# A change to a kernel

A Trainium2 kernel in Tile. Each change is traced through the code before it is run; then its result is given, and at the end why.

## The inputs

From the reference program:

~~~python
D_MODEL = 1024
BATCH = 1
SEQ = 1024
DEPTH = 1
HEAD_DIM = 64
MIX_WIDTH = D_MODEL
N_FOX_HEADS = MIX_WIDTH // (2 * HEAD_DIM)
N_SWA_HEADS = MIX_WIDTH // (2 * HEAD_DIM)
N_SWA_KV_HEADS = 2
SWA_GROUP = N_SWA_HEADS // N_SWA_KV_HEADS
WINDOW = 128
Q_BLOCK = 128
ROPE_THETA = 10000.0
N_MEM = 256
N_XATTN_HEADS = 4
XATTN_HEAD_DIM = D_MODEL // N_XATTN_HEADS
N_GROUPS = 4
EXPERTS_PER_GROUP = 8
N_EXPERTS = N_GROUPS * EXPERTS_PER_GROUP
TOP_K_IN_GROUP = 2
D_EXPERT = 512
ROW_BLOCK = 128
LN_EPS = 1e-5
FOX_W = N_FOX_HEADS * HEAD_DIM
SWA_Q_W = N_SWA_HEADS * HEAD_DIM
SWA_KV_W = N_SWA_KV_HEADS * HEAD_DIM
IN_SIZES = (FOX_W, FOX_W, FOX_W, N_FOX_HEADS, SWA_Q_W, SWA_KV_W, SWA_KV_W)
IN_PROJ_W = sum(IN_SIZES)
kernel_name = 'hybrid_fox_swa_sink_hmoe_deepnorm'
~~~

The reference program's inputs, by name, type and shape:

~~~text
x: float32 [1, 1024, 1024]
mem: float32 [1, 256, 1024]
positions: int32 [1, 1024]
w_in: float32 [1, 1024, 2312]
b_forget: float32 [1, 8]
sinks: float32 [1, 8]
w_mix_out: float32 [1, 1024, 1024]
ln_mix_g: float32 [1, 1024]
ln_mix_b: float32 [1, 1024]
w_xq: float32 [1, 1024, 1024]
w_xkv: float32 [1, 1024, 2048]
w_xout: float32 [1, 1024, 1024]
ln_x_g: float32 [1, 1024]
ln_x_b: float32 [1, 1024]
w_route_group: float32 [1, 1024, 4]
b_route_group: float32 [1, 4]
w_route_expert: float32 [1, 4, 1024, 8]
b_route_expert: float32 [1, 4, 8]
w_exp_gate: float32 [1, 32, 1024, 512]
w_exp_up: float32 [1, 32, 1024, 512]
w_exp_down: float32 [1, 32, 512, 1024]
ln_ffn_g: float32 [1, 1024]
ln_ffn_b: float32 [1, 1024]
~~~

## The kernel

This version passes the check below. Parts that the changes do not touch are left out, as marked.

~~~python
import math
from contextlib import ExitStack
import numpy as np
import concourse.bass as bass
import concourse.tile as tile
from concourse import mybir
from concourse._compat import with_exitstack
F32 = mybir.dt.float32
F32R = mybir.dt.float32r
BF16 = mybir.dt.bfloat16
I32 = mybir.dt.int32
U32 = mybir.dt.uint32
AF = mybir.ActivationFunctionType
OP = mybir.AluOpType
AX = mybir.AxisListType
P = 128
T = 1024
NT = T // P
D = 1024
ND = D // P
NEXP = 32
DE = 512
NEG = -1.0e30
ALPHA = 2.0 ** 0.25
EPS = 1e-5
SLOTS = 46
WSLOTS = 27
CAPE = 1024
FAR = 1 << 20
def f(ap):
    return ap.bitcast(F32)
def MANUAL(tc):
    return None
@with_exitstack
def layer(ctx, tc, xT, x, memT, pos, wqk, wv, wf, wsq, wskv, b_forget, sinks, w_out, g1, b1,
          wxkv, wxqT, wxo, g2, b2, wr, br, wgu, wd, g3, b3, invf, out, dbg=None):
    nc = tc.nc
    consts = ctx.enter_context(tc.tile_pool(name="consts", bufs=1))
    sm = ctx.enter_context(tc.tile_pool(name="small", bufs=2))
    ps = ctx.enter_context(tc.tile_pool(name="ps", bufs=1, space=bass.MemoryType.PSUM))
    dr = ctx.enter_context(tc.tile_pool(name="dr", bufs=1, space=bass.MemoryType.DRAM))
    pools = ExitStack()
    s4p = pools.enter_context(tc.tile_pool(name="s4", bufs=SLOTS))
    man = MANUAL(tc)
    if man is not None:
        ctx.enter_context(man)
    def s4(name, shape=(P, 1024), dt=F32):
        return s4p.tile(list(shape), dt, tag="s4", name=name)
    def pw1(name, shape=(P, 512), dt=F32):
        return ps.tile(list(shape), dt, tag="w", name=name, bufs=4)
    def pS(name, shape=(P, 1024)):
        return ps.tile(list(shape), F32, tag="S", name=name, bufs=2)
    pav = pw1
    mm = nc.tensor.matmul
    def split(raw, hi, lo):
        nc.scalar.activation(hi, raw, AF.Copy)
        nc.vector.tensor_sub(lo, raw, f(hi))
    def mm3(o, ah, al, bh, bl, st, sp):
        mm(o, ah, bh, start=st, stop=False, skip_group_check=True)
        mm(o, ah, bl, start=False, stop=False, skip_group_check=True)
        mm(o, al, bh, start=False, stop=sp, skip_group_check=True)
    class Stream:
        def __init__(self, name, srcs, shape, ahead=2):
            self.name, self.srcs, self.shape, self.ahead = name, srcs, list(shape), ahead
            self.raw, self.hl = {}, {}
            self.nl = self.ns = 0
        def load(self, n):
            while self.nl < min(n, len(self.srcs)):
                r = s4(self.name + "r", self.shape)
                nc.sync.dma_start(r, self.srcs[self.nl])
                self.raw[self.nl] = r
                self.nl += 1
        def split(self, n):
            self.load(n)
            while self.ns < min(n, len(self.srcs)):
                hi, lo = s4(self.name + "h", self.shape, F32R), s4(self.name + "l", self.shape, F32R)
                split(self.raw.pop(self.ns), hi, lo)
                self.hl[self.ns] = (hi, lo)
                self.ns += 1
        def get(self, i, pre=1):
            self.split(i + 1)
            self.load(i + 1 + self.ahead)
            self.split(i + 1 + pre)
            return self.hl.pop(i)
    def weave(main, fill):
        for want in main:
            got = 0.0
            while got < want:
                c = next(fill, None)
                if c is None:
                    break
                got += c
    def drain(g):
        for _ in g:
            pass
    def bcast(name, src, pool=None, n=D):
        v_ = s4(name, (P, n)) if pool is None else pool.tile([P, n], F32, name=name)
        nc.gpsimd.dma_start(v_, bass.AP(tensor=src.tensor, offset=src.offset, ap=[[0, P], [1, n]]))
        return v_
    oT_d = dr.tile([NT, P, ND, P], F32, name="oT_d")
    h1_d = dr.tile([T, D], F32, name="h1_d")
    h2_d = dr.tile([T, D], F32, name="h2_d")
    c_d = dr.tile([8, T], F32, name="c_d")
    xr, kvr = [], []
    wf_sb = consts.tile([P, ND, 32], F32, name="wf_sb")
# ... lines 106 to 115 left out
    bf_sb = consts.tile([8, 1], F32, name="bf_sb")
    nc.gpsimd.dma_start(bf_sb, b_forget)
    jp = consts.tile([P, P], I32, name="jp")
    nc.gpsimd.iota(jp, pattern=[[1, P]], base=0, channel_multiplier=-1)
    identF = consts.tile([P, P], F32, name="identF")
    nc.vector.tensor_scalar(identF, jp, 0.0, None, op0=OP.is_equal)
    identR = consts.tile([P, P], F32R, name="identR")
    nc.vector.tensor_copy(identR, identF)
    identB = consts.tile([P, P], BF16, name="identB")
    nc.vector.tensor_copy(identB, identF)
    low = consts.tile([P, P], BF16, name="low")
    nc.vector.tensor_scalar(low, jp, 0.0, None, op0=OP.is_gt)
    onesB = consts.tile([P, P], BF16, name="onesB")
    nc.vector.memset(onesB, 1.0)
    maskW = consts.tile([P, 2, 256], BF16, name="maskW")
    mask0 = consts.tile([P, 2, 256], BF16, name="mask0")
# ... lines 132 to 136 left out
    causal = consts.tile([P, P], BF16, name="causal")
    nc.vector.tensor_scalar(causal, jp, 0.0, -NEG, op0=OP.is_gt, op1=OP.mult)
    sel = consts.tile([P, 8], F32, name="sel")
# ... lines 140 to 142 left out
    SQ = Stream("wsq", [wsq[2 * a:2 * a + 2].rearrange("k p c -> p k c") for a in range(4)], (P, 2, 512))
    WV = Stream("wv", [wv[h, 4 * a:4 * a + 4].rearrange("k p c -> p k c") for h in range(2) for a in range(2)],
                (P, 4, 256))
    QK = Stream("wqk", [wqk[i] for i in range(8)], (P, 8, P))
    WK = Stream("wk", [wxkv[c] for c in range(8)], (P, 8, P))
    WO = Stream("wo", [w_out[k] for k in range(ND)], (P, 1024))
    XQ = Stream("wxq", [wxqT[c] for c in range(8)], (P, 1024))
    WVm = Stream("wvm", [wxkv[8 + c] for c in range(8)], (P, 8, P))
    XO = Stream("wxo", [wxo[c] for c in range(8)], (P, 1024))
    ME = [Stream("mem", [memT[4 * a:4 * a + 4].rearrange("k p m -> p k m") for a in range(2)], (P, 4, 256))
          for _ in range(2)]
    KV = [pS("pkv", (P, 4, 256)) for _ in range(2)]
    pf = [pw1("pf") for _ in range(2)]
    xh, xl, wk_h, wk_l = [], [], [], []
# ... lines 157 to 182 left out
    cs_ = s4("cs_", (P, 2, NT, 32))
    cosT, sinT = cs_[:, 0], cs_[:, 1]
    if True:
        rt = s4("rt", (P, 4, NT, 32))
        pi = consts.tile([P, NT], I32, name="pi")
        nc.gpsimd.dma_start(pi, pos)
        pf_ = consts.tile([P, NT], F32, name="pf_")
        nc.vector.tensor_copy(pf_, pi)
        iv = consts.tile([P, 32], F32, name="iv")
        nc.gpsimd.dma_start(iv, bass.AP(tensor=invf.tensor, offset=invf.offset, ap=[[0, P], [1, 32]]))
# ... lines 193 to 213 left out
    nsink = consts.tile([P, 8], F32, name="nsink")
    sinkB = consts.tile([P, 8], F32, name="sinkB")
    nc.gpsimd.dma_start(sinkB, bass.AP(tensor=sinks.tensor, offset=sinks.offset, ap=[[0, P], [1, 8]]))
# ... lines 217 to 219 left out
    KH = [s4("KH", dt=F32R) for _ in range(2)]
    KL = [s4("KL", dt=F32R) for _ in range(2)]
    Vs = s4("Vs", (P, NT, P))
    def rope_(o, z, n, t):
        t2 = s4("t2", (P, n, 2, 32))
        z4 = z.rearrange("p (h a d) -> p h a d", a=2, d=32)
        o4 = o.rearrange("p (h a d) -> p h a d", a=2, d=32)
        cb = cosT[:, t, None, :].to_broadcast([P, 2 * n, 32])
        sb = sinT[:, t, None, :].to_broadcast([P, n, 32])
        nc.vector.tensor_mul(o.rearrange("p (h d) -> p h d", d=32), z.rearrange("p (h d) -> p h d", d=32), cb)
        nc.vector.tensor_mul(t2[:, :, 0], z4[:, :, 1], sb)
        nc.vector.tensor_mul(t2[:, :, 1], z4[:, :, 0], sb)
        nc.gpsimd.tensor_sub(o4[:, :, 0], o4[:, :, 0], t2[:, :, 0])
        nc.gpsimd.tensor_add(o4[:, :, 1], o4[:, :, 1], t2[:, :, 1])
    def k_rope(t):
        src = KV[t // 4][:, t % 4]
        nc.scalar.activation(Vs[:, t, :], src[:, 128:256], AF.Copy)
        kt = sm.tile([P, P], F32, name="kt")
        rope_(kt, src[:, 0:128], 2, t)
        nk = sm.tile([P, 4, 2, 64], F32R, name="nk", tag="o2k")
        k3 = kt.rearrange("p (h d) -> p h d", d=64)
        for c in range(2):
            nc.scalar.activation(nk[:, 0:2, c], k3, AF.Copy)
            nc.vector.tensor_sub(nk[:, 2:4, c], k3, f(nk[:, 0:2, c]))
        return nk
    def k_flip(t, nk):
        ts = slice(t * P, t * P + P)
        nk2 = nk.rearrange("p h a d -> p h (a d)")
        pt = pw1("ptk", (P, 4, P), F32R)
        for a in range(4):
            nc.tensor.transpose(pt[:, a], nk2[:, a], identR)
        for g in range(2):
            nc.vector.tensor_copy(KH[g][:, ts], f(pt[:, g]))
            nc.scalar.activation(KL[g][:, ts], f(pt[:, 2 + g]), AF.Copy)
# ... lines 254 to 257 left out
        ts = slice(t * P, t * P + P)
# ... lines 259 to 269 left out
    def q_flip(t):
        n2 = qst[t].rearrange("p h a d -> p h (a d)")
        qs_t = s4("qsw", (P, 8, P), F32R)
        for b in range(2):
            pt = pw1("ptq", (P, 4, P), F32R)
            for a in range(4):
                nc.tensor.transpose(pt[:, a], n2[:, 4 * b + a], identR)
            if b:
                nc.vector.tensor_copy(qs_t[:, 4:8], f(pt))
            else:
                nc.scalar.activation(qs_t[:, 0:4], f(pt), AF.Copy)
        qst[t] = qs_t
    V = {}
    def v_proj(half, t):
        if t % 4 == 0:
            V[half, t // 4] = s4("V", (P, 4, 256))
        pv = pw1("pv", (P, 256))
        ts = slice(t * P, t * P + P)
        for k in range(ND):
            h_, l_ = WV.hl[2 * half + k // 4]
            mm3(pv, xh[k][:, ts], xl[k][:, ts], h_[:, k % 4], l_[:, k % 4], k == 0, k == ND - 1)
            yield 328
        nc.scalar.activation(V[half, t // 4][:, t % 4], pv, AF.Copy)
    def swa_main():
        st = {}
        def score(t, g):
# ... lines 296 to 299 left out
            S = pS("Ss", (P, 4, 256))
# ... lines 301 to 308 left out
        def soft1(t, g):
            S = st[t, g]
            m_ = sm.tile([P, 4], F32, name="m_")
            nc.vector.tensor_reduce(m_, S, axis=AX.X, op=OP.max, negate=True)
            nc.vector.tensor_tensor(m_, m_, nsink[:, 4 * g:4 * g + 4], op=OP.min)
            es = sm.tile([P, 4], F32, name="es")
            nc.vector.tensor_sub(es, m_, nsink[:, 4 * g:4 * g + 4])
            nc.scalar.activation(es, es, AF.Exp)
            l_ = sm.tile([P, 4], F32, name="l_")
# ... lines 318 to 322 left out
        def soft2(t, g):
            p_, l_, es = st[t, g]
            nc.vector.tensor_add(l_, l_, es)
            nc.vector.reciprocal(l_, l_)
            for j in range(4):
                nc.vector.tensor_scalar(p_[:, j], p_[:, j], l_[:, j:j + 1], None, op0=OP.mult)
        def flip(t, g):
            p_ = st[t, g][0]
            pw = s4("ptw", (P, 2, 512))
            for kb in range(2 if t else 1):
                pt = pw1("ptp", (P, 4, P))
                for j in range(4):
                    nc.tensor.transpose(pt[:, j], p_[:, j, kb * P:kb * P + P], identF)
                if kb:
                    nc.vector.tensor_copy(pw[:, kb], pt.rearrange("p a b -> p (a b)"))
                else:
                    nc.scalar.activation(pw[:, kb], pt.rearrange("p a b -> p (a b)"), AF.Copy)
            st[t, g] = pw
        def value(t):
            av = pw1("avs")
            nk = 2 if t else 1
            for kb in range(nk):
                for g in range(2):
                    mm(av[64 * g:64 * g + 64, :], Vs[:, max(t - 1, 0) + kb, 64 * g:64 * g + 64],
                       st[t, g][:, kb], start=kb == 0, stop=kb == nk - 1, skip_group_check=True)
            o_ = sm.tile([P, 4, P], F32, name="osw", tag="o2k")
            nc.scalar.activation(o_.rearrange("p a b -> p (a b)"), av, AF.Copy)
            nc.gpsimd.dma_start(oT_d[t][:, 4:8, :], o_)
# ... lines 351 to 375 left out
    def fill1():
        for t in range(2, NT):
            yield from q_proj(t)
            yield from v_proj(0, t - 2)
        QK.load(2)
        yield from v_proj(0, 6)
        yield from v_proj(0, 7)
        WV.split(4)
        for t in range(NT):
            yield from v_proj(1, t)
            if t == 3:
                QK.split(1)
# ... lines 388 to 406 left out
    def fox_proj(p, res):
        QS = []
# ... lines 409 to 422 left out
        KS = [s4("KS", (P, T), F32R) for _ in range(2)]
# ... lines 424 to 436 left out
        CB = [bcast("cB", c_d[2 * p + h, :]) for h in range(2)]
        res.append((QS, KS, K2, CB))
    def fox_main(p, QS, KS, K2, CB, scale):
        st, PT = {}, {}
        def score(i, h):
# ... lines 442 to 444 left out
            S = pS("S")
# ... lines 446 to 455 left out
            m_ = sm.tile([P, 1], F32, name="fm")
# ... lines 457 to 459 left out
            l_ = sm.tile([P, 1], F32, name="fl")
            nc.scalar.activation(p_[:, 0:n], S[:, 0:n], AF.Exp, bias=m_, scale=-1.0, accum_out=l_)
            st[i, h] = (p_, l_)
        def soft2(i, h):
            n = (i + 1) * P
            p_, l_ = st[i, h]
            nc.vector.reciprocal(l_, l_)
            nc.vector.tensor_scalar(p_[:, 0:n], p_[:, 0:n], l_, None, op0=OP.mult)
# ... lines 468 to 483 left out
        def value(i2):
# ... lines 485 to 495 left out
            o_ = sm.tile([P, 2, P], F32, name="ofx", tag="o2k")
# ... lines 497 to 538 left out
    nhalf = consts.tile([P, 1], F32, name="nhalf")
    nc.vector.memset(nhalf, -0.5)
    def norm1(y, res_, o):
        nc.vector.scalar_tensor_tensor(o, res_, ALPHA, y, op0=OP.mult, op1=OP.add)
        st6 = sm.tile([P, 2, 6], F32, name="st6")
        for a in range(2):
            nc.vector.bn_stats(st6[:, a], o[:, a * 512:a * 512 + 512])
        mv = sm.tile([P, 2], F32, name="mv")
        nc.vector.bn_aggr(mv, st6)
        rs = sm.tile([P, 1], F32, name="rs")
        nc.gpsimd.tensor_scalar(rs, mv[:, 1:2], EPS, None, op0=OP.add)
        nc.gpsimd.tensor_tensor(rs, rs, nhalf, op=OP.pow)
        return mv, rs
    def norm2(t_, mv, rs, g, b, o):
        nc.vector.scalar_tensor_tensor(t_, t_, mv[:, 0:1], g, op0=OP.subtract, op1=OP.mult)
        nc.vector.scalar_tensor_tensor(o, t_, rs, b, op0=OP.mult, op1=OP.add)
    g1v, b1v = bcast("g1v", g1), bcast("b1v", b1)
    wo = [WO.hl[k] for k in range(8)]
    raw_o, raw_x, o_hl = {}, {}, {}
    def ld_o(t):
        if t < NT:
            raw_o[t] = s4("ot", (P, ND, P))
            nc.sync.dma_start(raw_o[t], oT_d[t])
    def ld_x(t):
        if t < NT:
            raw_x[t] = s4("xt")
            nc.sync.dma_start(raw_x[t], x[t * P:t * P + P, :])
    def sp_o(t):
        if t < NT:
            a, b = s4("oh", (P, ND, P), F32R), s4("ol", (P, ND, P), F32R)
            split(raw_o.pop(t), a, b)
            o_hl[t] = (a, b)
    h1T, h1s = {}, {}
    def h1_flip(t):
        h1 = h1s.pop(t)
        a_, b_ = s4("h1h", (P, ND, P), F32R), s4("h1l", (P, ND, P), F32R)
        for n in range(2):
            pt = pw1("pth", (P, 4, P))
            for j in range(4):
                nc.tensor.transpose(pt[:, j], h1[:, (4 * n + j) * P:(4 * n + j + 1) * P], identF)
            split(pt, a_[:, 4 * n:4 * n + 4], b_[:, 4 * n:4 * n + 4])
        h1T[t] = (a_, b_)
# ... lines 581 to 607 left out
    Ah, Al = [], []
# ... lines 609 to 633 left out
    pTx, pxs = {}, {}
    def x_flip(t):
        p8 = pxs.pop(t).rearrange("p a (c b) -> p (a c) b", b=P)
        th, tl = s4("Pxh", (P, 8, P), F32R), s4("Pxl", (P, 8, P), F32R)
        for n in range(2):
            pt = pw1("ptx", (P, 4, P))
            for j in range(4):
                nc.tensor.transpose(pt[:, j], p8[:, 4 * n + j], identF)
            split(pt, th[:, 4 * n:4 * n + 4], tl[:, 4 * n:4 * n + 4])
        pTx[t] = (th, tl)
    for t in range(NT):
        a_, b_ = h1T.pop(t)
        S = pS("Sx", (P, 4, 256))
        S2 = S.rearrange("p a b -> p (a b)")
        for k in range(ND):
            for n in range(2):
                c = slice(n * 512, n * 512 + 512)
                mm3(S2[:, c], a_[:, k], b_[:, k], Ah[k][:, c], Al[k][:, c], k == 0, k == ND - 1)
            if k == 5 and t > 0:
                x_flip(t - 1)
        m_ = sm.tile([P, 4], F32, name="xm")
        nc.vector.tensor_reduce(m_, S, axis=AX.X, op=OP.max)
        nc.vector.tensor_scalar(m_, m_, -0.0625, None, op0=OP.mult)
        p_ = s4("Px", (P, 4, 256))
        l_ = sm.tile([P, 4], F32, name="xl_")
# ... lines 659 to 671 left out
    Bh, Bl = [], []
    def b_main():
        m_ = [ME[1].get(0), ME[1].get(1)]
        for h in range(4):
            vh, vl = s4("vh", (P, 2, 256), F32R), s4("vl", (P, 2, 256), F32R)
            for c in range(2):
                hi, lo = WVm.get(2 * h + c)
                if c == 0:
                    XO.load(2 * h + 2)
                pk = pw1("pvm", (P, 256))
                for k in range(ND):
                    mh, ml = m_[k // 4]
                    mm3(pk, hi[:, k], lo[:, k], mh[:, k % 4], ml[:, k % 4], k == 0, k == ND - 1)
                split(pk, vh[:, c], vl[:, c])
                yield 2600
            ws = [XO.get(2 * h, pre=1), XO.get(2 * h + 1, pre=0)]
            for mb in range(2):
                ms = slice(mb * P, mb * P + P)
                Bh.append(s4("Bh", dt=F32R))
                Bl.append(s4("Bl", dt=F32R))
                for n in range(2):
                    cs = slice(n * 512, n * 512 + 512)
                    pb = pw1("pb")
                    for c in range(2):
                        wh, wl = ws[c]
                        mm3(pb, vh[:, c, ms], vl[:, c, ms], wh[:, cs], wl[:, cs], c == 0, c == 1)
                    split(pb, Bh[2 * h + mb][:, cs], Bl[2 * h + mb][:, cs])
            yield 5200
    gb = b_main()
    next(gb)
    next(gb)
    x_flip(NT - 1)
    drain(gb)
    g2v, b2v = bcast("g2v", g2), bcast("b2v", b2)
    wr_sb = consts.tile([P, ND, 36], F32, name="wr_sb")
    nc.gpsimd.dma_start(wr_sb, wr)
    brB = bcast("brB", br, consts, 36)
    logit = consts.tile([P, NT, 36], F32, name="logit")
    i36 = consts.tile([P, 36], I32, name="i36")
    nc.gpsimd.iota(i36, pattern=[[1, 36]], base=0, channel_multiplier=0)
    desc = consts.tile([P, 36], F32, name="desc")
    nc.vector.tensor_scalar(desc, i36, -1.0, 64.0, op0=OP.mult, op1=OP.add)
    base = consts.tile([P, 36], F32, name="base")
    nc.vector.tensor_scalar(base[:, 0:4], i36[:, 0:4], 1024.0, None, op0=OP.mult)
    nc.vector.tensor_scalar(base[:, 4:36], i36[:, 4:36], -4.0, 1024.0, op0=OP.add, op1=OP.mult)
    tok = consts.tile([P, NT], I32, name="tok")
    nc.gpsimd.iota(tok, pattern=[[P, NT]], base=0, channel_multiplier=1)
    M36 = consts.tile([P, NT, 36], BF16, name="M36")
    Mc = consts.tile([P, NT + 1, 36], BF16, name="Mc")
    nc.vector.memset(Mc[:, 0], 0.0)
    prow = consts.tile([P, NT, 8], I32, name="prow")
# ... lines 723 to 725 left out
    y_d = dr.tile([2 * T, D], F32, name="y_d")
# ... lines 727 to 730 left out
    asg = consts.tile([P, NT, 2], I32, name="asg")
    for c in range(2):
        nc.gpsimd.iota(asg[:, :, c], pattern=[[2 * P, NT]], base=c, channel_multiplier=2)
    nc.vector.tensor_copy(prow[:, :, 5:7], asg)
    nc.vector.tensor_copy(prow[:, :, 0], tok)
    rec_d = dr.tile([NEXP * CAPE, 1], I32, name="rec_d")
    grec_d = dr.tile([4 * T, 8], I32, name="grec_d")
    nc.gpsimd.dma_start(rec_d.rearrange("(p c) o -> p (c o)", p=P), far[:, 0:256])
    nc.gpsimd.dma_start(grec_d.rearrange("(p c) o -> p (c o)", p=P), far[:, 0:256])
    scat = []
    def first_max(v, m, n, nt, oh):
        dsc = desc[:, None, 0:n].to_broadcast([P, nt, n])
        nc.vector.tensor_tensor(oh, v, m[:, :, None].to_broadcast([P, nt, n]), op=OP.is_equal)
        nc.vector.tensor_mul(oh, oh, dsc)
        w_ = sm.tile([P, NT], F32, name="w_")
        nc.vector.tensor_reduce(w_[:, 0:nt], oh, axis=AX.X, op=OP.max)
        nc.vector.tensor_tensor(oh, oh, w_[:, 0:nt, None].to_broadcast([P, nt, n]), op=OP.is_equal)
    def route(t0, nt):
        ts = slice(t0, t0 + nt)
        lg = logit[:, ts, 0:4]
        q_ = sm.tile([P, nt, 8], F32, name="rq")
        mg, sg, e1, e2, dx, g1_, g2_ = [q_[:, :, i] for i in range(7)]
        ex = sm.tile([P, nt, 4], F32, name="rex")
        goh = sm.tile([P, nt, 4], F32, name="goh")
        nc.vector.tensor_reduce(mg, lg, axis=AX.X, op=OP.max)
        nc.vector.tensor_sub(ex, lg, mg[:, :, None].to_broadcast([P, nt, 4]))
        nc.scalar.activation(ex, ex, AF.Exp)
        nc.vector.tensor_reduce(sg, ex, axis=AX.X, op=OP.add)
        first_max(lg, mg, 4, nt, goh)
        big = sm.tile([P, nt, 4], F32, name="big")
        nc.vector.tensor_scalar(big, goh, -NEG, NEG, op0=OP.mult, op1=OP.add)
        el = sm.tile([P, nt, 32], F32, name="el")
        for t in range(nt):
# ... lines 764 to 766 left out
        oh1 = sm.tile([P, nt, 32], F32, name="oh1")
        oh2 = sm.tile([P, nt, 32], F32, name="oh2")
        nc.vector.tensor_reduce(e1, el, axis=AX.X, op=OP.max)
        first_max(el, e1, 32, nt, oh1)
        nc.vector.scalar_tensor_tensor(el, oh1, 2.0 * NEG, el, op0=OP.mult, op1=OP.add)
        nc.vector.tensor_reduce(e2, el, axis=AX.X, op=OP.max)
# ... lines 773 to 775 left out
        nc.vector.scalar_tensor_tensor(sg, dx, 1.0, sg, op0=OP.add, op1=OP.mult)
        gates = prow[:, ts, 3:5].bitcast(F32)
        nc.vector.reciprocal(g1_, sg)
        nc.vector.tensor_mul(g2_, g1_, dx)
        nc.vector.tensor_copy(gates, q_[:, :, 5:7])
        nc.vector.tensor_copy(M36[:, ts, 0:4], goh)
        nc.vector.tensor_add(M36[:, ts, 4:36], oh1, oh2)
        pr = pav("pr", (P, nt, 36))
        for t in range(nt):
            mm(pr[:, t], low, M36[:, t0 + t], start=True, stop=False)
            mm(pr[:, t], onesB, Mc[:, t0 + t], start=False, stop=True)
            nc.vector.tensor_add(Mc[:, t0 + t + 1], Mc[:, t0 + t], M36[:, t0 + t])
        rk = sm.tile([P, nt, 36], F32, name="rk")
        nc.vector.tensor_add(rk, pr, base[:, None, :].to_broadcast([P, nt, 36]))
        pw = sm.tile([P, nt, 3], F32, name="pw")
        nc.vector.tensor_mul(goh, goh, rk[:, :, 0:4])
        nc.vector.tensor_mul(oh1, oh1, rk[:, :, 4:36])
        nc.vector.tensor_mul(oh2, oh2, rk[:, :, 4:36])
        nc.vector.tensor_reduce(pw[:, :, 0], goh, axis=AX.X, op=OP.add)
        nc.vector.tensor_reduce(pw[:, :, 1], oh1, axis=AX.X, op=OP.add)
        nc.vector.tensor_reduce(pw[:, :, 2], oh2, axis=AX.X, op=OP.add)
        nc.vector.tensor_copy(prow[:, ts, 1:3], pw[:, :, 1:3])
        gp = sm.tile([P, NT, 3], I32, name="gp")
        nc.vector.tensor_copy(gp[:, 0:nt, 0], pw[:, :, 0])
# ... lines 800 to 806 left out
        for t in range(nt):
            new = []
            for c in (1, 2):
                new.append(nc.gpsimd.indirect_dma_start(
                    out=rec_d, out_offset=bass.IndirectOffsetOnAxis(ap=prow[:, t0 + t, c:c + 1], axis=0),
                    in_=asg[:, t0 + t, c - 1:c], in_offset=None))
            new.append(nc.gpsimd.indirect_dma_start(
                out=grec_d, out_offset=bass.IndirectOffsetOnAxis(ap=gp[:, t, 0:1], axis=0),
                in_=prow[:, t0 + t, :], in_offset=None))
            for i_ in new:
                for j_ in scat:
                    tc.declare_no_dep(i_.ins, j_.ins, reason="distinct slots")
                scat.append(i_)
    WG = {}
    def ld_w(e, ks, q=None):
        if e < NEXP:
            for k in ks:
                w_ = wp.tile([P, 1024], F32, tag="w", name="wgu" if k < ND else "wd")
                (q or nc.sync).dma_start(w_, wgu[e, k * P:k * P + P].rearrange("p a c -> p (a c)") if k < ND
                                       else wd[e, (k - ND) * P:(k - ND + 1) * P])
                WG[e, k] = w_
    h2s, hrs = {}, {}
    def ld_h1(t):
        if t < NT:
            hrs[t] = s4("hr")
            nc.sync.dma_start(hrs[t], h1_d[t * P:t * P + P, :])
    def h2_flip(t):
        h2 = h2s.pop(t)
        h2T = s4("h2T", (P, ND, P))
        for n in range(2):
            pt = pw1("pt2", (P, 4, P))
            for j in range(4):
                nc.tensor.transpose(pt[:, j], h2[:, (4 * n + j) * P:(4 * n + j + 1) * P], identF)
            nc.scalar.activation(h2T[:, 4 * n:4 * n + 4], pt, AF.Copy)
        return h2T
    def h2_route(t, h2T):
        pl = pw1("pl", (P, 36))
        for k in range(ND):
            mm(pl, h2T[:, k], wr_sb[:, k], start=k == 0, stop=k == ND - 1)
        nc.vector.tensor_add(logit[:, t], pl, brB)
        route(t, 1)
    ld_h1(0)
    for t in range(NT):
        th, tl = pTx.pop(t)
        py = pS("py2")
        ld_h1(t + 1)
        for k in range(8):
            for n in range(2):
                c = slice(n * 512, n * 512 + 512)
                mm3(py[:, c], th[:, k], tl[:, k], Bh[k][:, c], Bl[k][:, c], k == 0, k == 7)
            if k == 4 and t > 0:
                h2T = h2_flip(t - 1)
            if k == 6 and t > 0:
                h2_route(t - 1, h2T)
        h2 = s4("h2")
        mv, rs = norm1(py, hrs.pop(t), h2)
        norm2(h2, mv, rs, g2v, b2v, h2)
        nc.gpsimd.dma_start(h2_d[t * P:t * P + P, :], h2)
        h2s[t] = h2
    h2_route(NT - 1, h2_flip(NT - 1))
    if dbg == "h2":
        for t in range(NT):
            d_ = s4("d_")
            nc.sync.dma_start(d_, h2_d[t * P:t * P + P, :])
            nc.sync.dma_start(out[t * P:t * P + P, :], d_)
        return
    pools.close()
    m4p = ctx.enter_context(tc.tile_pool(name="m4", bufs=1, reuse_waits="tile"))
    def m4(name, tag, bufs, shape=(P, 1024), dt=F32):
        return m4p.tile(list(shape), dt, tag=tag, name=name, bufs=bufs)
    wp = ctx.enter_context(tc.tile_pool(name="wp", bufs=WSLOTS, reuse_waits="tile"))
    g3v, b3v = bcast("g3v", g3, m4p), bcast("b3v", b3, m4p)
    pc = pw1("pc", (P, 36))
    mm(pc, onesB, Mc[:, NT], start=True, stop=True)
    cnt = consts.tile([P, 36], I32, name="cnt")
    nc.vector.tensor_copy(cnt, pc)
    cls = consts.tile([1, NEXP + 1], I32, name="cls")
    nc.vector.tensor_scalar(cls[:, 0:NEXP], cnt[0:1, 4:36], 1, 0, op0=OP.subtract, op1=OP.max)
    nc.vector.tensor_scalar(cls[:, 0:NEXP], cls[:, 0:NEXP], 2 * P - 1, None, op0=OP.min)
    nc.vector.tensor_scalar(cls[:, 0:NEXP], cls[:, 0:NEXP], 5, None, op0=OP.arith_shift_right)
    ov = sm.tile([1, 2], F32, name="ov")
    nc.vector.tensor_reduce(ov[:, 0:1], pc[0:1, 4:36], axis=AX.X, op=OP.max)
    nc.vector.tensor_reduce(ov[:, 1:2], pc[0:1, 0:3], axis=AX.X, op=OP.max)
    nc.vector.scalar_tensor_tensor(cls[:, NEXP:NEXP + 1], ov[:, 0:1], 2.0, ov[:, 1:2], op0=OP.mult, op1=OP.max)
    NK = 11
    ri = m4("ri", "r0", 6, (NEXP, 2 * P), I32)
    nc.gpsimd.dma_start(ri, rec_d.rearrange("(e c) o -> e (c o)", e=NEXP)[:, 0:2 * P])
    rs_ = m4("rs_", "r0", 6, (NEXP, 2 * P), I32)
    rf = m4("rf", "xg", 3, (NEXP, 8, P))
    rf2 = m4("rf2", "xg", 3, (NEXP, 8, P))
    kinds = {}
    def kcol(key):
        n = kinds[key] = len(kinds)
        return rf[:, n] if n < 8 else rf2[:, n - 8]
    nc.vector.tensor_scalar(rs_, ri, 1, None, op0=OP.arith_shift_right)
    for r0, n in ((0, 64), (64, 64), (P, P)):
        k_ = kcol(("t", r0))
        nc.vector.tensor_copy(k_[:, 0:n], rs_[:, r0:r0 + n])
        if n < P:
            nc.gpsimd.memset(k_[:, n:P], 0.0)
    for r0 in (0, 64, P, P + 64):
        k_ = kcol(("A", r0))
        for h in range(2):
            nc.vector.tensor_scalar(k_[:, 64 * h:64 * h + 64], ri[:, r0:r0 + 64], 2.0, float(h),
                                    op0=OP.mult, op1=OP.add)
    for r0 in (0, 64, P, P + 64):
        k_ = kcol(("B", r0))
        for h in range(4):
            nc.gpsimd.tensor_scalar(k_[:, 32 * h:32 * h + 32], ri[:, r0:r0 + 32], 4.0, float(h),
                                    op0=OP.mult, op1=OP.add)
    assert len(kinds) == NK
    pi_ = pw1("pi_", (P, NK, NEXP))
    for c in range(NK):
        nc.tensor.transpose(pi_[:, c], rf[:, c] if c < 8 else rf2[:, c - 8], identF[0:NEXP, 0:NEXP])
    idx = consts.tile([P, NK, NEXP], I32, name="idx")
    nc.vector.tensor_copy(idx, pi_)
    def ix(key, e):
        return idx[:, kinds[key], e:e + 1]
    half = consts.tile([P, 1], I32, name="half")
    nc.vector.memset(half[0:64], 0)
# ... lines 927 to 929 left out
    ET = mybir.EngineType
    def free(i_, keys):
        for k_ in keys:
            tc.declare_no_dep(i_.ins, group=k_, reason="distinct rows")
    def gather(dst, src, ix_, lim):
        return nc.gpsimd.indirect_dma_start(
            out=dst, out_offset=None, in_=src, in_offset=bass.IndirectOffsetOnAxis(ap=ix_, axis=0),
            bounds_check=lim, oob_is_err=False)
    def xp(xg, xt_, r0, n, part):
        rows = slice(r0, r0 + n)
        pt = pw1("ptg", (P, 4, n))
        for j in range(4):
            c = 4 * part + j
            nc.tensor.transpose(pt[:, j], xg[rows, c * P:c * P + P], identF[rows, rows])
        dst = xt_[:, 4 * part:4 * part + 4, rows]
        if part:
            nc.vector.tensor_copy(dst, pt)
        else:
            nc.scalar.activation(dst, pt, AF.Copy)
    class Unit:
        def __init__(self, R, e, dst):
            self.R, self.e, self.dst = R, e, dst
# ... lines 952 to 965 left out
        def flip(self):
            nb = 2 if self.R == 64 else 1
            pt = pw1("pta", (P, nb, P))
            for c in range(nb):
                nc.tensor.transpose(pt[:, c], self.a[:, c * P:c * P + P], identF)
            self.aT = m4("aT", "aT", 3, (P, nb, P))
            nc.vector.tensor_copy(self.aT, pt)
        def down(self):
# ... lines 974 to 984 left out
            nc.scalar.activation(y_, py, AF.Copy)
            i_ = nc.gpsimd.indirect_dma_start(
                out=y2 if R == 64 else y4, out_offset=bass.IndirectOffsetOnAxis(ap=self.dst, axis=0),
                in_=y_, in_offset=None, bounds_check=2 * T * n - 1, oob_is_err=False)
            free(i_, [f"y{g}" for g in range(4)] + [f"c{g}" for g in range(4) if g != e // 8])
            tc.add_to_no_dep_group(f"y{e // 8}", i_.ins)
    PEN, ACT_, DVE_, POOL = ET.PE, ET.Activation, ET.DVE, ET.Pool
    EW = [PEN, ACT_, DVE_, POOL]
    gra = m4("gra", "gra", 1, (P, 4, 8, 8), I32)
    nc.sync.dma_start(gra.rearrange("p g j c -> p g (j c)"),
                      grec_d.rearrange("(g p j) c -> p g (j c)", p=P, j=8))
    cb = {}
    def comb_res(g, j, pool=False):
        ts = [wp.tile([P, 1024], F32, tag="w", name=n) if pool else m4(n, "r0", 6) for n in ("hh", "r0", "r1")]
        gather(ts[0], h2_d, gra[:, g, j, 0:1], T - 1)
        cb[g, j] = ts
    def comb_load(g, j):
        if (g, j) not in cb:
            comb_res(g, j)
        hh, r0, r1 = cb[g, j]
        gr = gra[:, g, j]
        for r_, c in ((r0, 5), (r1, 6)):
            i_ = gather(r_, y_d, gr[:, c:c + 1], 2 * T - 1)
            free(i_, [f"y{a}" for a in range(4) if a != g])
            tc.add_to_no_dep_group(f"c{g}", i_.ins)
    def comb_wres(g, j):
        comb_res(g, j, True)
    def comb_a(g, j):
        hh, r0, r1 = cb[g, j]
        gt = gra[:, g, j, 3:5].bitcast(F32)
        nc.scalar.activation(r0, r0, AF.Copy, scale=gt[:, 0:1])
        nc.vector.scalar_tensor_tensor(r0, r1, gt[:, 1:2], r0, op0=OP.mult, op1=OP.add)
        nc.vector.scalar_tensor_tensor(r1, hh, ALPHA, r0, op0=OP.mult, op1=OP.add)
        st6 = sm.tile([P, 2, 6], F32, name="st6")
        for a in range(2):
            nc.vector.bn_stats(st6[:, a], r1[:, a * 512:a * 512 + 512])
        mv = sm.tile([P, 2], F32, name="mv")
        nc.vector.bn_aggr(mv, st6)
        cb[g, j] = hh, r1, mv
    def comb_b(g, j, again=False):
        hh, r1, mv = cb.pop((g, j))
        rs = sm.tile([P, 1], F32, name="rs")
        nc.gpsimd.tensor_scalar(rs, mv[:, 1:2], EPS, None, op0=OP.add)
        nc.gpsimd.tensor_tensor(rs, rs, nhalf, op=OP.pow)
        norm2(r1, mv, rs, g3v, b3v, hh)
        i_ = nc.gpsimd.indirect_dma_start(
            out=out, out_offset=bass.IndirectOffsetOnAxis(ap=gra[:, g, j, 0:1], axis=0),
            in_=hh, in_offset=None, bounds_check=T - 1, oob_is_err=False)
        if not again:
            free(i_, ["out"])
            tc.add_to_no_dep_group("out", i_.ins)
    def comb_ab(g, j):
        comb_a(g, j)
        comb_b(g, j)
    CE = [ET.DVE, ET.Pool, ET.Activation]
    def comb_rest(g, j0, n_g):
        for j in range(j0, 9):
            if j < 8:
                when(n_g > j * P if j > j0 else None, comb_load, g, j)
            if j > j0:
                when(n_g > (j - 1) * P if j - 1 > j0 else None, comb_ab, g, j - 1)
    def when(cond, fn, *a):
        if cond is None:
            fn(*a)
        else:
            with tc.If(cond):
                fn(*a)
    def block(e, n_e, j):
        iw = sm.tile([P, 4], I32, name="iw")
        r0 = e * CAPE + j * P
# ... lines 1055 to 1061 left out
        for u in range(2):
            iu_ = sm.tile([P, 1], I32, name="iu")
# ... lines 1064 to 1076 left out
    def overflow():
        for e in range(NEXP):
            n_e = nc.values_load(cnt[0:1, 4 + e:5 + e], engines=EW, min_val=0, max_val=T)
            with tc.If(n_e > 2 * P):
                ld_w(e, range(12), nc.gpsimd)
                for j in range(2, T // P):
                    with tc.If(n_e > j * P):
                        block(e, n_e, j)
        for g in range(4):
            n_g = nc.values_load(cnt[0:1, g:g + 1], engines=CE, min_val=0, max_val=T)
            for j in range(8):
                with tc.If(n_g > j * P):
                    comb_load(g, j)
                    comb_a(g, j)
                    comb_b(g, j, True)
    order = list(range(4))
    for g in range(3):
        for k in range(4):
            order += [8 * g + 4 + k, 8 * g + 8 + k]
    order = order[:20] + [20, 21, 24, 22, 23] + list(range(25, 32))
    assert sorted(order) == list(range(NEXP))
    xgs, xts, ns = {}, {}, {}
    def ld_g(s):
        if s < NEXP:
            e = order[s]
            ns[s] = nc.values_load(cnt[0:1, 4 + e:5 + e], engines=[POOL], min_val=0, max_val=T)
            xgs[s] = m4("xg", "xg", 3)
            gather(xgs[s][0:64], h2_d, idx[0:64, kinds["t", 0], e:e + 1], T - 1)
            with tc.If(ns[s] > 64):
                gather(xgs[s][64:128], h2_d, idx[0:64, kinds["t", 64], e:e + 1], T - 1)
    def nxt(s, part):
        if s < NEXP:
            xp(xgs[s], xts[s], 0, 64, part)
    def units(s, c):
        e = order[s]
        n = c // 2 + 1
        Rs = [64] * (n - 1) + [64 if c % 2 else 32]
        us = [Unit(R, e, ix(("A" if R == 64 else "B", 64 * i), e)) for i, R in enumerate(Rs)]
        if n > 2:
            xo_ = m4("xoT", "xoT", 1, (P, ND, P))
# ... lines 1117 to 1132 left out
    def step(s):
        e = order[s]
        if s + 1 < NEXP:
            xts[s + 1] = m4("xgT", "xgT", 2, (P, ND, P))
        xos[s] = m4("xo", "xo", 1)
        with tc.If(ns[s] > P):
            gather(xos[s], h2_d, ix(("t", P), e), T - 1)
        cl = nc.values_load(cls[0:1, e:e + 1], engines=EW, min_val=0, max_val=7)
        for c in tc.Switch({q: cl for q in EW}, 8):
            units(s, c)
    first, last, ng = {}, {}, {}
    def at(d, s, *job):
        d.setdefault(s, []).append(job)
# ... lines 1146 to 1150 left out
    for j in range(2):
        at(first, NEXP - 1, "wres", 3, j)
    def jobs(d, s):
        for kind, g, j in d.get(s, ()):
            if g not in ng:
                ng[g] = nc.values_load(cnt[0:1, g:g + 1], engines=CE, min_val=0, max_val=T)
            fn = {"load": comb_load, "wres": comb_wres, "ab": comb_ab}.get(kind)
            when(ng[g] > j * P, fn, g, j)
    ctx.enter_context(tc.manual_schedule())
    ld_g(0)
    ld_g(1)
    for s in range(3):
        ld_w(order[s], range(12))
    xts[0] = m4("xgT", "xgT", 2, (P, ND, P))
    nxt(0, 0)
    nxt(0, 1)
    for s in range(NEXP):
        ld_g(s + 2)
        jobs(first, s)
        step(s)
        if s + 3 < NEXP:
            ld_w(order[s + 3], range(12))
        if s == NEXP - 1:
            g = 3
            n_g = nc.values_load(cnt[0:1, g:g + 1], engines=CE, min_val=0, max_val=T)
# ... lines 1176 to 1180 left out
    when(n_g > 2 * P, comb_rest, g, 2, n_g)
    ov = nc.values_load(cls[0:1, NEXP:NEXP + 1], engines=EW, min_val=0, max_val=2 * T)
    with tc.If(ov > 4 * P):
        overflow()
_INVF = (10000.0 ** (-np.arange(32, dtype=np.float64) / 32)).astype(np.float32)
# ... lines 1186 to 1194 left out
    rows = [wo[:512]]
# ... lines 1196 to 1203 left out
    wgu = np.stack([a(i["w_exp_gate"])[0], a(i["w_exp_up"])[0]], axis=2)
# ... lines 1205 to 1216 left out
def kernel(**inputs):
# ... lines 1218 to 1223 left out
    for name, v in layout(inputs).items():
        v = np.ascontiguousarray(v)
        arrays[f"in_{name}_dram"] = v
        args.append(nc.dram_tensor(f"in_{name}_dram", v.shape, _mybir.dt.from_np(v.dtype), kind="ExternalInput").ap())
    out = nc.dram_tensor("out_0_dram", (1024, 1024), _mybir.dt.float32, kind="ExternalOutput").ap()
# ... lines 1229 to 1233 left out
~~~

## The check

Each version is built for the chip and then run in the instruction-level simulator with its race detector on. The run must end, and the outputs must be finite and agree with the reference within bounds. A version can fail by a data race, a semaphore race, a deadlock, NaN or inf, wrong values, a read of memory that it has not written, or a refusal by the build. The simulator fills memory that was never written with NaN and refuses most reads of bytes that still belong to an earlier tile. Tile gives a tile its slot at its first write; tiles of one tag take their slots in the order in which the code first writes them, while other ready work may be reordered; a deadlock over slots is found when the kernel is built.

## Change 1, to the kernel above

~~~diff
--- before.py
+++ after.py
@@ -23,10 +23,11 @@
 NEG = -1.0e30
 ALPHA = 2.0 ** 0.25
 EPS = 1e-5
-SLOTS = 46
-WSLOTS = 27
+SLOTS_A = 19
+SLOTS = 27
 CAPE = 1024
 FAR = 1 << 20
+LONG = {"xh", "xl", "woh", "wol", "Ah", "Al", "Bh", "Bl", "g2v", "b2v", "g1v", "b1v", "cs_", "cB"}
 def f(ap):
     return ap.bitcast(F32)
 def MANUAL(tc):
@@ -40,11 +41,14 @@
     ps = ctx.enter_context(tc.tile_pool(name="ps", bufs=1, space=bass.MemoryType.PSUM))
     dr = ctx.enter_context(tc.tile_pool(name="dr", bufs=1, space=bass.MemoryType.DRAM))
     pools = ExitStack()
-    s4p = pools.enter_context(tc.tile_pool(name="s4", bufs=SLOTS))
+    s4p = ctx.enter_context(tc.tile_pool(name="s4", bufs=SLOTS))
+    s4a = pools.enter_context(tc.tile_pool(name="s4a", bufs=SLOTS_A))
     man = MANUAL(tc)
     if man is not None:
         ctx.enter_context(man)
     def s4(name, shape=(P, 1024), dt=F32):
+        if name in LONG:
+            return s4a.tile(list(shape), dt, tag="s4a", name=name)
         return s4p.tile(list(shape), dt, tag="s4", name=name)
     def pw1(name, shape=(P, 512), dt=F32):
         return ps.tile(list(shape), dt, tag="w", name=name, bufs=4)
@@ -649,8 +653,6 @@
             for n in range(2):
                 c = slice(n * 512, n * 512 + 512)
                 mm3(S2[:, c], a_[:, k], b_[:, k], Ah[k][:, c], Al[k][:, c], k == 0, k == ND - 1)
-            if k == 5 and t > 0:
-                x_flip(t - 1)
         m_ = sm.tile([P, 4], F32, name="xm")
         nc.vector.tensor_reduce(m_, S, axis=AX.X, op=OP.max)
         nc.vector.tensor_scalar(m_, m_, -0.0625, None, op0=OP.mult)
@@ -700,7 +702,7 @@
     gb = b_main()
     next(gb)
     next(gb)
-    x_flip(NT - 1)
+    x_flip(0)
     drain(gb)
     g2v, b2v = bcast("g2v", g2), bcast("b2v", b2)
     wr_sb = consts.tile([P, ND, 36], F32, name="wr_sb")
@@ -738,6 +740,19 @@
     nc.gpsimd.dma_start(rec_d.rearrange("(p c) o -> p (c o)", p=P), far[:, 0:256])
     nc.gpsimd.dma_start(grec_d.rearrange("(p c) o -> p (c o)", p=P), far[:, 0:256])
     scat = []
+    io_i = consts.tile([P, P], I32, name="io_i")
+    nc.gpsimd.iota(io_i, pattern=[[1, P]], base=1, channel_multiplier=0)
+    io1 = consts.tile([P, P], BF16, name="io1")
+    nc.vector.tensor_copy(io1, io_i)
+    tokc = consts.tile([P, NT, 2], BF16, name="tokc")
+    nc.gpsimd.iota(io_i[:, 0:NT], pattern=[[0, NT]], base=0, channel_multiplier=1)
+    nc.vector.tensor_copy(tokc[:, :, 0], io_i[:, 0:NT])
+    nc.gpsimd.iota(io_i[:, 0:NT], pattern=[[1, NT]], base=0, channel_multiplier=0)
+    nc.vector.tensor_copy(tokc[:, :, 1], io_i[:, 0:NT])
+    acc2 = consts.tile([P, 2, 2], F32, name="acc2")
+    nc.vector.memset(acc2, 0.0)
+    base1 = consts.tile([P, 2], F32, name="base1")
+    nc.vector.tensor_scalar(base1, base[:, 4:6], -1.0, 1.0, op0=OP.mult, op1=OP.add)
     def first_max(v, m, n, nt, oh):
         dsc = desc[:, None, 0:n].to_broadcast([P, nt, n])
         nc.vector.tensor_tensor(oh, v, m[:, :, None].to_broadcast([P, nt, n]), op=OP.is_equal)
@@ -745,6 +760,16 @@
         w_ = sm.tile([P, NT], F32, name="w_")
         nc.vector.tensor_reduce(w_[:, 0:nt], oh, axis=AX.X, op=OP.max)
         nc.vector.tensor_tensor(oh, oh, w_[:, 0:nt, None].to_broadcast([P, nt, n]), op=OP.is_equal)
+    xg2 = []
+    def first_rows():
+        ig = consts.tile([P, 2], I32, name="ig")
+        nc.vector.scalar_tensor_tensor(ig, acc2[:, :, 1], float(P), acc2[:, :, 0], op0=OP.mult, op1=OP.add)
+        for c in range(2):
+            x_ = s4("xg")
+            nc.gpsimd.indirect_dma_start(
+                out=x_, out_offset=None, in_=h2_d,
+                in_offset=bass.IndirectOffsetOnAxis(ap=ig[:, c:c + 1], axis=0))
+            xg2.append(x_)
     def route(t0, nt):
         ts = slice(t0, t0 + nt)
         lg = logit[:, ts, 0:4]
@@ -787,6 +812,18 @@
             nc.vector.tensor_add(Mc[:, t0 + t + 1], Mc[:, t0 + t], M36[:, t0 + t])
         rk = sm.tile([P, nt, 36], F32, name="rk")
         nc.vector.tensor_add(rk, pr, base[:, None, :].to_broadcast([P, nt, 36]))
+        vs = sm.tile([P, 2], F32, name="vs")
+        nc.vector.tensor_add(vs, rk[:, 0, 4:6], base1)
+        nc.vector.tensor_mul(vs, vs, M36[:, t0, 4:6])
+        oh = sm.tile([P, 2, P], BF16, name="oh")
+        nc.vector.tensor_tensor(oh, io1[:, None, :].to_broadcast([P, 2, P]),
+                                vs[:, :, None].to_broadcast([P, 2, P]), op=OP.is_equal)
+        po = pav("po", (P, 2, 2))
+        for c in range(2):
+            mm(po[:, c], oh[:, c], tokc[:, t0], start=True, stop=True)
+        nc.vector.tensor_add(acc2, acc2, po)
+        if t0 == NT - 1:
+            first_rows()
         pw = sm.tile([P, nt, 3], F32, name="pw")
         nc.vector.tensor_mul(goh, goh, rk[:, :, 0:4])
         nc.vector.tensor_mul(oh1, oh1, rk[:, :, 4:36])
@@ -817,14 +854,25 @@
                 for j_ in scat:
                     tc.declare_no_dep(i_.ins, j_.ins, reason="distinct slots")
                 scat.append(i_)
+    order = list(range(4))
+    for g in range(3):
+        for k in range(4):
+            order += [8 * g + 4 + k, 8 * g + 8 + k]
+    order = order[:20] + [20, 21, 24, 22, 23] + list(range(25, 32))
+    assert sorted(order) == list(range(NEXP))
     WG = {}
     def ld_w(e, ks, q=None):
         if e < NEXP:
             for k in ks:
-                w_ = wp.tile([P, 1024], F32, tag="w", name="wgu" if k < ND else "wd")
+                w_ = s4("wgu" if k < ND else "wd")
                 (q or nc.sync).dma_start(w_, wgu[e, k * P:k * P + P].rearrange("p a c -> p (a c)") if k < ND
                                        else wd[e, (k - ND) * P:(k - ND + 1) * P])
                 WG[e, k] = w_
+    todo = [(s, k) for s in range(NEXP) for k in range(12)]
+    def ld_ws(n):
+        while NEXP * 12 - len(todo) < n and todo:
+            s, k = todo.pop(0)
+            ld_w(order[s], [k])
     h2s, hrs = {}, {}
     def ld_h1(t):
         if t < NT:
@@ -854,6 +902,8 @@
             for n in range(2):
                 c = slice(n * 512, n * 512 + 512)
                 mm3(py[:, c], th[:, k], tl[:, k], Bh[k][:, c], Bl[k][:, c], k == 0, k == 7)
+            if k == 2 and t + 1 < NT:
+                x_flip(t + 1)
             if k == 4 and t > 0:
                 h2T = h2_flip(t - 1)
             if k == 6 and t > 0:
@@ -863,6 +913,7 @@
         norm2(h2, mv, rs, g2v, b2v, h2)
         nc.gpsimd.dma_start(h2_d[t * P:t * P + P, :], h2)
         h2s[t] = h2
+        ld_ws(6 + 1 * t)
     h2_route(NT - 1, h2_flip(NT - 1))
     if dbg == "h2":
         for t in range(NT):
@@ -874,7 +925,6 @@
     m4p = ctx.enter_context(tc.tile_pool(name="m4", bufs=1, reuse_waits="tile"))
     def m4(name, tag, bufs, shape=(P, 1024), dt=F32):
         return m4p.tile(list(shape), dt, tag=tag, name=name, bufs=bufs)
-    wp = ctx.enter_context(tc.tile_pool(name="wp", bufs=WSLOTS, reuse_waits="tile"))
     g3v, b3v = bcast("g3v", g3, m4p), bcast("b3v", b3, m4p)
     pc = pw1("pc", (P, 36))
     mm(pc, onesB, Mc[:, NT], start=True, stop=True)
@@ -888,38 +938,21 @@
     nc.vector.tensor_reduce(ov[:, 0:1], pc[0:1, 4:36], axis=AX.X, op=OP.max)
     nc.vector.tensor_reduce(ov[:, 1:2], pc[0:1, 0:3], axis=AX.X, op=OP.max)
     nc.vector.scalar_tensor_tensor(cls[:, NEXP:NEXP + 1], ov[:, 0:1], 2.0, ov[:, 1:2], op0=OP.mult, op1=OP.max)
-    NK = 11
+    kinds = {k_: n for n, k_ in enumerate(
+        [("t", 0), ("t", 64), ("t", P)] + [(a, r0) for a in "AB" for r0 in (0, 64, P, P + 64)])}
     ri = m4("ri", "r0", 6, (NEXP, 2 * P), I32)
     nc.gpsimd.dma_start(ri, rec_d.rearrange("(e c) o -> e (c o)", e=NEXP)[:, 0:2 * P])
-    rs_ = m4("rs_", "r0", 6, (NEXP, 2 * P), I32)
-    rf = m4("rf", "xg", 3, (NEXP, 8, P))
-    rf2 = m4("rf2", "xg", 3, (NEXP, 8, P))
-    kinds = {}
-    def kcol(key):
-        n = kinds[key] = len(kinds)
-        return rf[:, n] if n < 8 else rf2[:, n - 8]
-    nc.vector.tensor_scalar(rs_, ri, 1, None, op0=OP.arith_shift_right)
-    for r0, n in ((0, 64), (64, 64), (P, P)):
-        k_ = kcol(("t", r0))
-        nc.vector.tensor_copy(k_[:, 0:n], rs_[:, r0:r0 + n])
-        if n < P:
-            nc.gpsimd.memset(k_[:, n:P], 0.0)
-    for r0 in (0, 64, P, P + 64):
-        k_ = kcol(("A", r0))
-        for h in range(2):
-            nc.vector.tensor_scalar(k_[:, 64 * h:64 * h + 64], ri[:, r0:r0 + 64], 2.0, float(h),
-                                    op0=OP.mult, op1=OP.add)
-    for r0 in (0, 64, P, P + 64):
-        k_ = kcol(("B", r0))
-        for h in range(4):
-            nc.gpsimd.tensor_scalar(k_[:, 32 * h:32 * h + 32], ri[:, r0:r0 + 32], 4.0, float(h),
-                                    op0=OP.mult, op1=OP.add)
-    assert len(kinds) == NK
-    pi_ = pw1("pi_", (P, NK, NEXP))
-    for c in range(NK):
-        nc.tensor.transpose(pi_[:, c], rf[:, c] if c < 8 else rf2[:, c - 8], identF[0:NEXP, 0:NEXP])
-    idx = consts.tile([P, NK, NEXP], I32, name="idx")
-    nc.vector.tensor_copy(idx, pi_)
+    rt_ = m4("rt_", "r0", 6, (NEXP, 8, NEXP), I32)
+    nc.vector.transpose(rt_.rearrange("p b e -> p (b e)"), ri)
+    idx = consts.tile([P, len(kinds), NEXP], I32, name="idx")
+    nc.vector.memset(idx[64:128, 0:2], 0)
+    for q in range(4):
+        rows = slice(32 * q, 32 * q + 32)
+        if q < 2:
+            nc.vector.tensor_scalar(idx[rows, 0:2], rt_[:, q:4:2], 1, None, op0=OP.arith_shift_right)
+        nc.vector.tensor_scalar(idx[rows, 2], rt_[:, 4 + q], 1, None, op0=OP.arith_shift_right)
+        nc.vector.tensor_scalar(idx[rows, 3:7], rt_[:, q % 2:8:2], 2.0, float(q // 2), op0=OP.mult, op1=OP.add)
+        nc.vector.tensor_scalar(idx[rows, 7:11], rt_[:, 0:8:2], 4.0, float(q), op0=OP.mult, op1=OP.add)
     def ix(key, e):
         return idx[:, kinds[key], e:e + 1]
     half = consts.tile([P, 1], I32, name="half")
@@ -995,7 +1028,7 @@
                       grec_d.rearrange("(g p j) c -> p g (j c)", p=P, j=8))
     cb = {}
     def comb_res(g, j, pool=False):
-        ts = [wp.tile([P, 1024], F32, tag="w", name=n) if pool else m4(n, "r0", 6) for n in ("hh", "r0", "r1")]
+        ts = [s4(n) if pool else m4(n, "r0", 6) for n in ("hh", "r0", "r1")]
         gather(ts[0], h2_d, gra[:, g, j, 0:1], T - 1)
         cb[g, j] = ts
     def comb_load(g, j):
@@ -1089,17 +1122,14 @@
                     comb_load(g, j)
                     comb_a(g, j)
                     comb_b(g, j, True)
-    order = list(range(4))
-    for g in range(3):
-        for k in range(4):
-            order += [8 * g + 4 + k, 8 * g + 8 + k]
-    order = order[:20] + [20, 21, 24, 22, 23] + list(range(25, 32))
-    assert sorted(order) == list(range(NEXP))
     xgs, xts, ns = {}, {}, {}
     def ld_g(s):
         if s < NEXP:
             e = order[s]
             ns[s] = nc.values_load(cnt[0:1, 4 + e:5 + e], engines=[POOL], min_val=0, max_val=T)
+            if s < 2:
+                xgs[s] = xg2[s]
+                return
             xgs[s] = m4("xg", "xg", 3)
             gather(xgs[s][0:64], h2_d, idx[0:64, kinds["t", 0], e:e + 1], T - 1)
             with tc.If(ns[s] > 64):
@@ -1159,8 +1189,7 @@
     ctx.enter_context(tc.manual_schedule())
     ld_g(0)
     ld_g(1)
-    for s in range(3):
-        ld_w(order[s], range(12))
+    ld_ws(36)
     xts[0] = m4("xgT", "xgT", 2, (P, ND, P))
     nxt(0, 0)
     nxt(0, 1)
@@ -1168,8 +1197,7 @@
         ld_g(s + 2)
         jobs(first, s)
         step(s)
-        if s + 3 < NEXP:
-            ld_w(order[s + 3], range(12))
+        ld_ws(12 * (s + 4))
         if s == NEXP - 1:
             g = 3
             n_g = nc.values_load(cnt[0:1, g:g + 1], engines=CE, min_val=0, max_val=T)
~~~

### Trace

1. Hunks in order.
   - `SLOTS = 46` and `WSLOTS = 27` become `SLOTS_A = 19` and `SLOTS = 27`, and `LONG` is new.
   - Pool `s4` moves to `ctx`. New pool and tag `s4a` sits in `pools`, and `s4()` routes by name.
   - `x_flip(t - 1)` leaves the score loop, `x_flip(0)` replaces `x_flip(NT - 1)`, and `x_flip(t + 1)` enters the `py2` loop.
   - New consts are `io_i`, `io1`, `tokc`, `acc2`, `base1`, `ig`. New small tiles are `vs`, `oh`. New PSUM tile `po` has tag `w`.
   - `first_rows` gathers two `xg` tiles in tag `s4`.
   - `order` moves up. `ld_w` uses `s4`, and `ld_ws` loads weights in sequence, some of them early.
   - Pool `wp` goes. `idx` is built from a VectorE transpose, not TensorE transposes. `comb_res` and `ld_g` follow.

2. Space. Before, the first phase held 46 slots of 4 KiB, 184 KiB; now 27 + 19 = 46. After `pools.close()` the old code had 27 `wp` slots plus `m4`; now `s4` keeps 27 and the 19 freed slots leave `m4` the same region. New consts are 512 + 256 + 32 + 16 + 8 + 8 = 832 bytes, and new small tiles 2 × (8 + 512) = 1040. The Trainium skill gives about 208 KiB usable, so 24 KiB lies outside the slots. Printed consts come to about 13 KiB (taking the unprinted `far` as 1 KiB) and printed small tiles to about 7 KiB, so about 22 KiB with the growth. Left-out lines may add tiles, so the total is not closed exactly; the printed part fits.

3. Does `s4a` with 19 slots hold? `xh`, `xl` take 16, `cs_` 1, one pair of `cB` 2: 19. A second `cB` pair written while the first lives would make 20 once `cs_` is dead, so one broadcast would wait. The readers of the first pair need no new `s4a` tile in the printed lines, so that is a delay, not a cycle. Later sets are `woh`/`wol` 16 + `g1v`, `b1v` 2 = 18; `Ah`/`Al` 16; `Bh`/`Bl` 16 + `g2v`, `b2v` 2 = 18. The bodies of `fox_proj`, `out_main` and `a_main` are partly left out, so their interleaving is not judged.

4. Does the deferred flip overfill `s4` in `b_main`? After the score loop eight `Px` live. `ME[1]` gives 4. `WVm.get(0)` leaves hl0, hl1 and raw2 (5). `XO.load(2)` adds 2 and `vh`, `vl` 2: 21. `get(1)` peaks at 8 + 4 + 2 + 2 + 6 = 22. After the second `next(gb)`, `x_flip(0)` swaps one `Px` for two tiles: 7 + 2 + 4 + 2 + 3 + 2 = 20. `XO.get(0)` reaches 24 while raw1 is split, falls to 23, and `XO.get(1, pre=0)` loads raw3: 24. At h = 1 the start is 18 and the peak is again 24. All are below 27.

5. The `py2` loop. At t = 0 the live tiles are `hr` 2, `Px` 7, `Pxh`/`Pxl` 2; `x_flip(1)` adds 2 and frees one `Px`. After `h2` and `ld_ws(6)` there are 6 + 2 + 1 + 1 + 6 = 16. At t = 3: `Px` 3, flipped 2, `hr` 1, `h2` 1, weights 9 = 16. At t = 7: weights 13 and `h2`, then `h2T` and two `xg`. The last flip is `x_flip(7)` at t = 6, so `pTx.pop(7)` finds its entry; each `pTx[t]` is written one trip before its pop. Suspicion answered by `if k == 2 and t + 1 < NT:`.

6. `po` matmuls. lhsT is `oh[:, c]` [128, 128] BF16, rhs `tokc[:, t0]` [128, 2] BF16, both in SBUF. Two groups share a bank with `start=True` each. The skill's PSUM page says a second starter clears bits, not data, and each group is one closed matmul, so the first result survives. VectorE reads `po` once, with `acc2` in SBUF as its other input.

7. Values of the first rows. `rk` holds rank + base; `base1` is 1 − base for experts 0 and 1 (bases 0 and 1024), so `vs` is rank + 1 where chosen and 0 otherwise through `M36[:, t0, 4:6]`, written a few lines above. `io1` runs 1..128, exact in BF16, so 0 never matches. `tokc` holds p ≤ 127 and t ≤ 7, exact. One token matches each slot, so the eight sums leave (p, t). `ig` = 128·t + p equals `tok`. An empty slot gives 0, a valid row, so the gather without a bounds check stays inside `h2_d`. `order[0:2]` is 0, 1, matching columns 4 and 5.

8. Is `h2_d` complete when `first_rows` reads it? It runs at `t0 == NT - 1`, after the loop has traced all eight `dma_start(h2_d[...], h2)`. The skill's DMA page says one queue does not order two DMAs, so a completion wait is needed. The gather is an ordinary Tile read of `h2_d`, with no `declare_no_dep` on it, so Tile sets that wait.

9. `idx`. `ri` is [32, 256]. A transpose of 32×32 blocks, which the skill gives VectorE, makes `rt_[p, b, e]` = ri[e, 32b + p].
   - "t": q = 0 takes b = 0, 2; q = 1 takes b = 1, 3; rows 64–127 are zeroed by `memset(idx[64:128, 0:2], 0)`. Kind 2 takes b = 4 + q.
   - "A": row 64h + i needs h = q // 2 and block r0/32 + q % 2; `rt_[:, q % 2:8:2]` gives this.
   - "B": row 32q + i needs blocks 0, 2, 4, 6 with addend q; it matches.
   - The largest value is 4·2^20 + 3 if fillers are `FAR`, exact in fp32. Each instruction has one tensor input from partition 0 and writes at a quadrant start, so the two-input hang condition does not apply. Every byte of `idx` is written: kinds 0–1 by q < 2 and the memset, 2–10 by all four q. The skill does not state an int32 rule for this transpose; it is a data move of 4-byte elements.

10. Slots in the manual part. `ld_ws(36)` adds 23 loads to the 13. With two `xg` tiles alive, 25 weights fit, covering experts 0 and 1 (24). The rest wait on the sync queue until `xg2[0]` and the weights of step 0 are released; those readers are PE work that needs only weights 0–11. At s = 0 `ld_ws(48)` equals the old total after `ld_w(order[3])`; s = 15 gives 228, also the old figure; at s = 28 all 384 are issued. At s = 31 the live tiles are at most 12 weights plus 6 `wres`. No cycle. `gra` is issued on sync before the waiting loads.

11. Do `xg2` tiles suit their readers? `xp(xgs[s], ..., 0, 64, part)` and the 64..127 half in `units` (partly left out) read rows that the full 128-row gather wrote. `return` skips the `m4` gather, while `ns[s]` is set first. `s4` stays open, so the tiles survive `pools.close()`.

12. Weighing. No certain fault appears. The remaining risk is slot pressure in the left-out phases, where 46 shared slots became 27 and 19, and then the unclosed space total. The riskiest new access is the gather of `h2_d` in `first_rows`, closed by its place after the last traced `dma_start(h2_d[...])` with the dependency kept. The forecast is that the version passes.

Verdict before the run: it passes the check (chance of passing: 76 in 100).

### Result

The version passed the check.

## Why change 1 passed

A near version deadlocked:

~~~text
DeadlockException: Deadlock detected!
Tile wxoh_6352 (needed by I-6354, InstActivation from kernel.py::60) is waiting for a slot of tag 's4' of pool 's4' (bufs=27); all of that tag's slots are held by Pxh_5728, Pxh_5807, Pxh_5886, Pxh_5965, Pxh_6044, Pxh_6127, Pxh_6222, Pxh_6336, Pxl_5729, Pxl_5808, Pxl_5887, Pxl_5966, Pxl_6045, Pxl_6128, Pxl_6223, Pxl_6337, memh_6173, memh_6177, meml_6174, meml_6178, vh_6264, vl_6265, wvmh_6305, wvml_6306, wvmr_6303, wxor_6272, wxor_6274.
If the tiles on a line above must be live at the same time, raise bufs= for their tag or give some of them another tag.
  line 1232, in kernel: with _tile.TileContext(nc) as tc:
~~~

From that version to this one (the hunks that bear on the fault; 11 others are left out):

~~~diff
--- before.py
+++ after.py
@@ -654,6 +654,4 @@
                 c = slice(n * 512, n * 512 + 512)
                 mm3(S2[:, c], a_[:, k], b_[:, k], Ah[k][:, c], Al[k][:, c], k == 0, k == ND - 1)
-            if k == 5 and t > 0:
-                x_flip(t - 1)
         m_ = sm.tile([P, 4], F32, name="xm")
         nc.vector.tensor_reduce(m_, S, axis=AX.X, op=OP.max)
@@ -705,5 +703,5 @@
     next(gb)
     next(gb)
-    x_flip(NT - 1)
+    x_flip(0)
     drain(gb)
     g2v, b2v = bcast("g2v", g2), bcast("b2v", b2)
@@ -859,4 +903,6 @@
                 c = slice(n * 512, n * 512 + 512)
                 mm3(py[:, c], th[:, k], tl[:, k], Bh[k][:, c], Bl[k][:, c], k == 0, k == 7)
+            if k == 2 and t + 1 < NT:
+                x_flip(t + 1)
             if k == 4 and t > 0:
                 h2T = h2_flip(t - 1)
~~~

The near version stopped in `b_main`; tag `s4` has 27 slots. A tile takes its slot at its first write, so live tiles beyond 27 must wait (the code's `bufs=SLOTS` and Tile's rule).

In the near version every score trip after the first flipped the previous trip's `Px`, and `x_flip(NT - 1)` flipped the last one after the second `next(gb)`. Each `Px` tile became `Pxh` plus `Pxl`, both held until the `py2` loop, which comes after `drain(gb)`. The message lists 16 such tiles, plus four `mem`, `vh`, `vl`, three `wvm` and two `wxor`: 27. `wxoh`, the first tile of `XO.get(0)`'s split, then has no slot. The flipped tiles are read only after `b_main` finishes, and `b_main` needs `wxoh`: a cycle.

Here seven tiles stay unflipped. `x_flip(0)` gives 7 + 2 = 9 in place of 16, so the same point holds 20. `XO.get(0)` peaks at 24, as does h = 1. The other flips move to `if k == 2 and t + 1 < NT:`, each run one trip before its `pTx.pop`, by which time `b_main` has ended.

The remaining hunks add the early gather of `first_rows`, the early weights and the new `idx`; the near version had none of these, so its run says nothing about them.

The trace in hindsight. The forecast was right. Step 4 decided it: its counts, 20 after `x_flip(0)`, 24 in `XO.get(0)`, 18 at the start of h = 1 and 24 again, recount correctly, and the message's 27 confirms the same method with 16 in place of 9. Step 5's 16 at t = 0 and t = 3, and step 10's 25, 228 and 384, also recount. Steps 2 and 3 rested on left-out lines, step 2 also on a guess for `far`; the pass settles both doubts, that the space fits and that `s4a` holds with 19 slots, for build and simulator. Whether a chip treats the int32 VectorE transpose of step 9 the same way is not run.

To carry over. When one shared slot tag is split or cut, count live tiles at each allocation between a tile's write and its last reader. Where a step turns one tile into two that are read much later, as `x_flip` does, check whether delaying it keeps the count under `bufs`.
